# A change to a kernel

A Trainium2 kernel in Tile. Each change is traced through the code before it is run; then its result is given, and at the end why.

## The inputs

From the reference program:

~~~python
D_MODEL = 1024
BATCH = 1
SEQ = 1024
DEPTH = 1
DEC_BATCH = 1
DEC_SEQ = 32
PAST_LEN = 2048
CHUNK = 64
A_HEADS = 16
A_KV_HEADS = 2
A_HEAD_DIM = 64
A_GROUP = A_HEADS // A_KV_HEADS
WINDOW = 128
WIN_CHUNKS = WINDOW // CHUNK
A_Q_W = A_HEADS * A_HEAD_DIM
A_KV_W = A_KV_HEADS * A_HEAD_DIM
NUM_BUCKETS = 32
MAX_DISTANCE = 128
B_HEADS = 8
B_KEY_DIM = 128
B_VAL_DIM = D_MODEL // B_HEADS
B_KEY_W = B_HEADS * B_KEY_DIM
B_VAL_W = B_HEADS * B_VAL_DIM
D_FF = 2816
CONV_W = 3
PLE_DIM = 256
EPS = 1e-6
NEG_INF = -1e30
_SPLIT_SIZES = (A_Q_W, A_KV_W, A_KV_W, B_KEY_W, B_KEY_W, B_VAL_W, B_VAL_W, D_MODEL, D_MODEL)
IN_COLS = sum(_SPLIT_SIZES)
SPLIT_POINTS = tuple(int(s) for s in np.cumsum(_SPLIT_SIZES)[:-1])
kernel_name = "hybrid_swa_hgrn2_convffn_stream_step"
_drawn_inputs = setup_inputs
def setup_inputs(seed: int = 0) -> dict:
    key = jax.random.key(seed)
    ks = jax.random.split(key, 32)
    f32 = jnp.float32
    def nrm(k, shape, scale):
        return jax.random.normal(k, shape, f32) * scale
    def gain(k, shape):
        return 1.0 + 0.05 * jax.random.normal(k, shape, f32)
    w_cache = min(WINDOW, PAST_LEN)
    return {
        "x_prompt": nrm(ks[0], (BATCH, SEQ, D_MODEL), 1.0),
        "x_sample": nrm(ks[1], (DEC_BATCH, DEC_SEQ, D_MODEL), 1.0),
        "cache_win_k": nrm(ks[2], (DEPTH, DEC_BATCH, w_cache, A_KV_HEADS, A_HEAD_DIM), 1.0),
        "cache_win_v": nrm(ks[3], (DEPTH, DEC_BATCH, w_cache, A_KV_HEADS, A_HEAD_DIM), 1.0),
        "state_hgrn": nrm(ks[4], (DEPTH, DEC_BATCH, B_HEADS, B_KEY_DIM, B_VAL_DIM), 0.5),
        "cache_ffn_conv": nrm(ks[5], (DEPTH, DEC_BATCH, CONV_W - 1, D_FF), 1.0),
        "p_prompt": nrm(ks[6], (DEPTH, BATCH, SEQ, PLE_DIM), 1.0),
        "p_sample": nrm(ks[7], (DEPTH, DEC_BATCH, DEC_SEQ, PLE_DIM), 1.0),
        "rel_bias_table": nrm(ks[8], (NUM_BUCKETS, A_HEADS), 0.5),
        "lb_logits": nrm(ks[9], (DEPTH + 1, B_KEY_W), 0.5),
        "g_pre_mix": gain(ks[10], (DEPTH, D_MODEL)),
        "w_in": nrm(ks[11], (DEPTH, D_MODEL, IN_COLS), D_MODEL ** -0.5),
        "attn_sinks": nrm(ks[12], (DEPTH, A_HEADS), 0.5),
        "g_hgrn_out": gain(ks[13], (DEPTH, B_VAL_DIM)),
        "w_br_a": nrm(ks[14], (DEPTH, A_Q_W, D_MODEL), A_Q_W ** -0.5),
        "w_br_b": nrm(ks[15], (DEPTH, B_VAL_W, D_MODEL), B_VAL_W ** -0.5),
        "w_out": nrm(ks[16], (DEPTH, D_MODEL, D_MODEL), D_MODEL ** -0.5),
        "g_post_mix": gain(ks[17], (DEPTH, D_MODEL)),
        "g_pre_ffn": gain(ks[18], (DEPTH, D_MODEL)),
        "w_up": nrm(ks[19], (DEPTH, D_MODEL, 2 * D_FF), D_MODEL ** -0.5),
        "w_conv": nrm(ks[20], (DEPTH, CONV_W, D_FF), CONV_W ** -0.5),
        "b_conv": nrm(ks[21], (DEPTH, D_FF), 0.02),
        "w_down": nrm(ks[22], (DEPTH, D_FF, D_MODEL), D_FF ** -0.5),
        "g_post_ffn": gain(ks[23], (DEPTH, D_MODEL)),
        "w_ple": nrm(ks[24], (DEPTH, PLE_DIM, D_MODEL), PLE_DIM ** -0.5),
        "w_ple_gate": nrm(ks[25], (DEPTH, D_MODEL, D_MODEL), D_MODEL ** -0.5),
    }
def setup_inputs(seed=0):
    import zlib
    import numpy as np
    out = dict(_drawn_inputs(seed))
    spreads = {}
    factors = {'attn_sinks': 8.0, 'b_conv': 4.99}
    for name, (base, spread) in spreads.items():
        noise = np.random.default_rng([zlib.crc32(name.encode()), seed]).standard_normal(out[name].shape)
        drawn = base * np.exp(spread * noise) if base else spread * noise
        out[name] = __import__('jax').numpy.asarray(drawn.astype(out[name].dtype))
    for name, factor in factors.items():
        out[name] = (out[name] * factor).astype(out[name].dtype)
    return out
~~~

## The kernel

This version passes the check below. Parts that the changes do not touch are left out, as marked.

~~~python
from contextlib import ExitStack
import numpy as np
import concourse.bass as bass
import concourse.tile as tile
from concourse import mybir
from concourse.masks import make_identity
from concourse._compat import with_exitstack
F32 = mybir.dt.float32
F32R = mybir.dt.float32r
I32 = mybir.dt.int32
AF = mybir.ActivationFunctionType
ALU = mybir.AluOpType
AX = mybir.AxisListType
P = 128
D = 1024
KT = 8
DFF = 2816
# ... lines 18 to 20 left out
T = 1056
GR = ((0, 384), (384, 384), (768, 288))
GMAX = 384
SO = 256
H = 264
G4 = tuple((H * g, H) for g in range(4))
M3 = 352
G3 = tuple((M3 * g, M3) for g in range(3))
T88 = ((0, 88), (88, 88), (176, 88))
T96 = ((0, P), (P, P), (2 * P, 96))
RUNS = ((-255, 15), (-90, 14), (-63, 13), (-45, 12), (-31, 11), (-22, 10), (-15, 9), (-11, 8),
        (-7, 7), (-6, 6), (-5, 5), (-4, 4), (-3, 3), (-2, 2), (-1, 1), (0, 0), (1, 17), (2, 18),
        (3, 19), (4, 20), (5, 21), (6, 22), (7, 23), (8, 24), (12, 25), (16, 26), (23, 27),
        (32, 28), (46, 29), (64, 30), (91, 31))
def bucket_rows():
    rows = np.zeros((32, 384), np.float32)
    for n, (lo, b) in enumerate(RUNS):
        hi = RUNS[n + 1][0] if n + 1 < len(RUNS) else 129
        rows[b, lo + 255:hi + 255] = 1.0
    return rows
def token_tiles(g):
    if g < 2:
        return ((0, P, False), (P, P, False), (2 * P, P, False))
    return ((0, P, False), (P, P, False), (SO, 32, True))
@with_exitstack
def layer_kernel(
    ctx: ExitStack, tc: tile.TileContext,
    x_prompt, x_sample, cache_win_k, cache_win_v, state_hgrn, cache_ffn_conv, p_prompt, p_sample,
    rel_bias_table, lb_logits, g_pre_mix, w_in, attn_sinks, g_hgrn_out, w_br_a, w_br_b, w_out,
    g_post_mix, g_pre_ffn, w_up, w_conv, b_conv, w_down, g_post_ffn, w_ple, w_ple_gate, buckets,
    y_prompt, y_sample, o_pk, o_pv, o_pstate, o_pconv, o_sk, o_sv, o_sstate, o_sconv,
):
    nc = tc.nc
    PSUM = bass.MemoryType.PSUM
    cp = ctx.enter_context(tc.tile_pool(name="cp", bufs=1, side="left"))
    wp = ctx.enter_context(tc.tile_pool(name="wp", bufs=1, side="left"))
    lctx = ExitStack()
    lp = lctx.enter_context(tc.tile_pool(name="lp", bufs=1, side="left"))
    dp = ctx.enter_context(tc.tile_pool(name="dp", bufs=1, space=bass.MemoryType.DRAM))
    n_names = [0]
    def nm(s):
        n_names[0] += 1
        return f"{s}_{n_names[0]}"
    def right(name, bufs=1):
        return tc.tile_pool(name=name, bufs=bufs, side="right", reuse_waits="tile")
    dma, gdma = nc.sync.dma_start, nc.gpsimd.dma_start
    V, S, G, E = nc.vector, nc.scalar, nc.gpsimd, nc.tensor
    def behind(*engines):
        st = ExitStack()
        for e in engines:
            ins = next(i for i in reversed(nc.cur_bb.bb.instructions) if i.engine == e.engine)
            st.enter_context(tc.issue_after(ins))
        return st
    ident = cp.tile([P, P], F32, name="ident")
    make_identity(nc, ident)
    ones = cp.tile([P, 1], F32, name="ones")
    V.memset(ones[:], 1.0)
    cmask = cp.tile([P, P], I32, name="cmask")
    gvec = cp.tile([P, 49], F32, name="gvec")
    cvec = cp.tile([P, 88], F32, name="cvec")
    cach = cp.tile([P, 44], F32, name="cach")
    g_pre, g_post, g_ffn, g_pffn = gvec[:, 0:8], gvec[:, 8:16], gvec[:, 16:24], gvec[:, 24:32]
    c0 = cp.tile([P, 8], F32, name="c0")
    c1 = cp.tile([P, 8], F32, name="c1")
    mc1 = cp.tile([P, 8], F32, name="mc1")
    gph = cp.tile([P, 8], F32, name="gph")
    ghh = cp.tile([P, 1], F32, name="ghh")
    nsink = cp.tile([P, 16], F32, name="nsink")
    tails = cp.tile([P, 2, 2, NF], F32, name="tails")
    rb_d = dp.tile([16, 24, 384], F32, name="rb_d")
    ya_d = [dp.tile([P, T], F32, name=f"ya_d{i}") for i in range(8)]
    yb_d = [dp.tile([P, T], F32, name=f"yb_d{i}") for i in range(8)]
    ta_d = [dp.tile([P, T], F32, name=f"ta_d{i}") for i in range(8)]
    tb_d = [dp.tile([P, T], F32, name=f"tb_d{i}") for i in range(8)]
    mx_d = [dp.tile([P, T], F32, name=f"mx_d{i}") for i in range(8)]
    xt_d = dp.tile([P, 8, T], F32, name="xt_d")
    h_d = [dp.tile([P, 4, 384], F32, name=f"h_d{a}") for a in range(2)]
    t_d = [dp.tile([P, 4, 384], F32, name=f"t_d{j}") for j in range(4)]
    x1_d = dp.tile([P, 8, T], F32, name="x1_d")
    ple_d = dp.tile([P, 8, T], F32, name="ple_d")
# ... lines 101 to 107 stand in the diff
        n = GR[g][1]
        ts = [lp.tile([P, 4, n], F32R, tag=f"{part}{g}{a}", name=nm(part)) for a in range(2)]
        return [ts[k // 4][:, k % 4, :] for k in range(8)]
    def rows_cols(src, r0, c, n, kt):
        return src[0, r0:r0 + kt * P, c:c + n].rearrange("(k p) c -> p k c", p=P), kt, n
    def in_cols(c):
        return rows_cols(w_in, 0, c, P, KT)
    plan = [in_cols(1024), in_cols(1152), in_cols(0)]
    GA = [in_cols(5376 + c * P) for c in range(8)]
    GB = [in_cols(6400 + c * P) for c in range(8)]
    GB_AT = (0, 3, 7)
    for i in range(8):
        plan.append(GA[i])
        if i in GB_AT:
            plan.append(GB[GB_AT.index(i)])
        if i < 7:
            plan.append(in_cols((i + 1) * P))
    plan.append(GB[3])
    n_first = len(plan)
    plan += GB[4:]
    plan += [rows_cols(w_br_a, 0, c * P, P, KT) for c in range(8)]
    plan += [rows_cols(w_br_b, 0, c * P, P, KT) for c in range(8)]
    plan += [rows_cols(w_out, 0, c * P, P, KT) for c in (*range(8), *range(8))]
    n_mix = len(plan)
    plan += [rows_cols(w_ple_gate, 0, c * P, P, KT) for c in (4, 5, 0, 1, 2, 3, 6, 7)]
    limit = [n_first]
    raws, ready, used = [], [], [0]
    def load_raw():
        src, kt, n = plan[len(raws)]
        raws.append(wp.tile([P, kt, n], F32, tag="wr", name=nm("wr"), bufs=2))
        dma(raws[-1][:], src)
    def load_next(at=None):
        _, kt, n = plan[len(ready)]
        if len(raws) == len(ready):
            load_raw()
        raw = raws[len(ready)]
        if at is None:
            hi = wp.tile([P, kt, n], F32R, tag="wb", name=nm("wh"), bufs=8)
            lo = wp.tile([P, kt, n], F32R, tag="wb", name=nm("wl"), bufs=8)
        else:
            hi, lo = at[:, 0], at[:, 1]
        if hi_on[0] == "act":
            S.copy(hi[:], raw[:])
        else:
            V.tensor_copy(hi[:], raw[:])
        V.tensor_tensor(lo[:], raw[:], hi[:].bitcast(F32), op=ALU.subtract)
        ready.append((hi, lo))
    hi_on = ["act"]
    def next_w(ahead=2):
        while len(ready) < min(limit[0], used[0] + 1 + ahead):
            load_next()
        used[0] += 1
        return ready[used[0] - 1]
    def product(ps, w, wsl, xh, xl, ks, first=True, last=True):
        for n, (kw, kx) in enumerate(ks):
            wh, wl = w[0][:, kw, wsl], w[1][:, kw, wsl]
            a, b = xh[kx], xl[kx]
            E.matmul(ps, wh, a, start=first and n == 0, stop=False)
            E.matmul(ps, wh, b, start=False, stop=False)
            E.matmul(ps, wl, a, start=False, stop=last and n == len(ks) - 1)
    ALL = slice(0, P)
    KS = tuple((k, k) for k in range(KT))
    def rsqrt(pool, out, v, n):
        bits = pool.tile([P, n], I32, tag="rsb", name=nm("rsb"), bufs=2)
        t = pool.tile([P, n], F32, tag="rst", name=nm("rst"), bufs=2)
        V.tensor_scalar(bits[:], v.bitcast(I32), 1, None, op0=ALU.logical_shift_right)
        V.tensor_scalar(bits[:], bits[:], -1.0, float(0x5F3759DF), op0=ALU.mult, op1=ALU.add)
        y = bits[:].bitcast(F32)
        for _ in range(3):
            V.scalar_tensor_tensor(t[:], y, -0.5, y, op0=ALU.mult, op1=ALU.mult)
            V.tensor_tensor(t[:], t[:], v, op=ALU.mult)
            V.scalar_tensor_tensor(out, t[:], 1.5, y, op0=ALU.add, op1=ALU.mult)
            y = out
    def split(hi, lo, src, scale=None):
        if scale is None:
            S.copy(hi, src)
            V.tensor_tensor(lo, src, hi.bitcast(F32), op=ALU.subtract)
        else:
            S.mul(hi, src, scale)
            V.scalar_tensor_tensor(lo, src, scale, hi.bitcast(F32), op0=ALU.mult, op1=ALU.subtract)
# ... lines 188 to 238 left out
    def norm_rows(rs, tiles, out):
        n = sum(m_ for _, m_ in tiles)
        t = tr_bank()
        for i, (c, m_) in enumerate(tiles):
# ... lines 243 to 248 left out
    with right("ap") as ap:
# ... lines 250 to 252 left out
        def k_parts(src, c, n):
            for i in range(2):
# ... lines 255 to 258 left out
                V.tensor_tensor(K2[i][a, c:c + n], src[a], K1[i][a, c:c + n].bitcast(F32),
                                op=ALU.subtract)
                V.tensor_copy(K2[i][z, c:c + n], K2[i][a, c:c + n].bitcast(F32))
        def v_parts(src, rows, n):
            s = src.rearrange("p (g d) -> p g d", g=2)
            S.copy(Vs[:rows, n, :, 0, :], s)
            V.tensor_tensor(Vs[:rows, n, :, 1, :], s, Vs[:rows, n, :, 0, :].bitcast(F32),
                            op=ALU.subtract)
# ... lines 267 to 286 left out
        def v_out(g, b):
# ... lines 288 to 299 left out
            for i, tile_ in enumerate(token_tiles(g)):
# ... lines 301 to 317 left out
        def q_out(i):
            def out(g, b):
# ... lines 320 to 322 left out
                if g == 2:
                    G.memset(qa[:, n:384].bitcast(F32), 0.0)
                    G.memset(qb[:, n:384].bitcast(F32), 0.0)
                S.mul(qa[0:64, :n], b[0:64, :n], -0.125)
                V.scalar_tensor_tensor(qa[64:128, :n], b[0:64, :n], -0.125, qa[0:64, :n].bitcast(F32),
                                       op0=ALU.mult, op1=ALU.subtract)
                S.mul(qb[64:128, :n], b[64:128, :n], -0.125)
                V.scalar_tensor_tensor(qb[0:64, :n], b[64:128, :n], -0.125,
                                       qb[64:128, :n].bitcast(F32), op0=ALU.mult, op1=ALU.subtract)
# ... lines 332 to 334 left out
        def bias_load(i):
# ... lines 336 to 341 left out
            G.memset(bias[0:64, :, 192:256], BIG)
            G.memset(bias[64:128, :, 0:64], BIG)
# ... lines 344 to 351 left out
        def scores(i, j):
# ... lines 353 to 357 left out
            for h, q in enumerate(qs[i, g]):
# ... lines 359 to 363 left out
            G.tensor_copy(sc[:m_, :, e_], nsink[:m_, 2 * i:2 * i + 2])
# ... lines 365 to 377 left out
        def turn(i, j):
# ... lines 379 to 383 left out
            for a, (_, kc, kn) in enumerate(tl):
# ... lines 385 to 389 left out
            else:
                sl = [(kn, slice(a * 256, a * 256 + 2 * m_)) for a, (_, _, kn) in enumerate(tl)]
# ... lines 392 to 395 left out
        def values(i, js):
# ... lines 397 to 399 left out
            for x, j in enumerate(js):
# ... lines 401 to 403 left out
                for a, (vt_, _, kn) in enumerate(tl):
# ... lines 405 to 418 left out
        def h_sums(k):
# ... lines 420 to 423 left out
            for part, t in zip(h_d, (La, Lb)):
                gdma(part[:, k, :], t[1][k].bitcast(F32))
            V.tensor_tensor(b11, b11, b12, op=ALU.subtract)
            V.tensor_tensor(b12, b12, b22, op=ALU.subtract)
            V.tensor_tensor(b22, b22, b11, op=ALU.add)
            V.tensor_tensor(b21, b21, b22, op=ALU.subtract)
            for j, b in enumerate((b22, b12, b11, b21)):
                gdma(t_d[j][:, k, :], b)
        with tc.tile_pool(name="np", bufs=1, side="right", reuse_waits="tile") as np_:
# ... lines 433 to 435 left out
            def stat_group(g, xt):
# ... lines 437 to 440 left out
                for n, (t, rows) in enumerate(xt):
# ... lines 442 to 446 left out
            def x_cols(g, xt, k):
                n_ = GR[g][1]
                b = tr_bank()
                for n, (t, rows) in enumerate(xt):
# ... lines 451 to 467 left out
            def vector_rows():
# ... lines 469 to 471 left out
                for r, a, n in ((0, g_post_mix, 8), (8, g_pre_ffn, 8), (16, g_post_ffn, 8),
                                (24, lb_logits, 16)):
                    gdma(gv[r:r + n], a.rearrange("o (r p) -> (o r) p", p=P))
                gdma(gv[40:41], g_hgrn_out)
                cv = np_.tile([88, P], F32, name="cvrows")
                gdma(cv[0:66], w_conv[0].rearrange("j (r p) -> (j r) p", p=P))
                gdma(cv[66:88], b_conv.rearrange("o (r p) -> (o r) p", p=P))
                cr = np_.tile([44, P], F32, name="crows")
                gdma(cr[:], cache_ffn_conv[0, 0].rearrange("j (r p) -> (j r) p", p=P))
# ... lines 481 to 486 left out
            def derived():
# ... lines 488 to 491 left out
                V.tensor_tensor(e[:, 0, :], l0, m[:], op=ALU.subtract)
                V.tensor_tensor(e[:, 1, :], l1, m[:], op=ALU.subtract)
# ... lines 494 to 503 left out
                G.memset(cm[:], -1.0)
                G.affine_select(out=cm[:], in_=cm[:], pattern=[[1, P]], compare_op=ALU.is_ge,
                                fill=0.0, base=0, channel_multiplier=-1)
                V.tensor_copy(cmask[:], cm[:])
                gdma(nsink[:], attn_sinks.to_broadcast([P, 16]))
                V.tensor_scalar(nsink[:], nsink[:], -1.0, None, op0=ALU.mult)
            def bias_rows():
                tb = np_.tile([32, 16], F32, name="tb")
                oh = np_.tile([32, 384], F32, name="oh")
                gdma(tb[:], rel_bias_table)
                gdma(oh[:], buckets)
# ... lines 515 to 527 left out
            xcs = [[x_cols(0, xt[0], k) for k in range(KT)], [], []]
            rs.append(stat_group(0, xt[0]))
            vectors(rows[:1])
            ws += [next_w(0) for _ in range(2)]
            rb.append(rows_of(0, rs[0]))
            banks = [[mm_bank() for _ in range(3)], [s_bank(), s_bank(), o_bank()]]
            for m in range(3 * KT + 1):
                g, k = m // KT, m % KT
                if m < 3 * KT:
# ... lines 537 to 546 left out
                if m == KT + 1:
                    vectors(rows[1:])
                    bias_rows()
                if m >= 1:
                    g, k = (m - 1) // KT, (m - 1) % KT
                    if g == 2 and k == 0:
                        banks.append([mm_bank() for _ in range(3)])
                    for w, b in zip(ws, banks[g]):
                        product(b[:, :GR[g][1]], w, ALL, La[g], Lb[g], KS[k:k + 1], k == 0, k == KT - 1)
                if m == KT + 3:
                    for b, out in zip(banks[0], outs):
                        out(0, b)
                if m == 2 * KT:
# ... lines 560 to 568 left out
        for i in range(8):
# ... lines 570 to 576 left out
            if i == 0:
                bias_load(0)
                for m, f in enumerate(v_rows + [cache_parts] + k_rows, 2):
# ... lines 580 to 599 left out
        TH.append(tp.tile([P, 4, 384], F32R, name=f"TH{j}"))
        TL.append(tp.tile([P, 4, 384], F32R, name=f"TL{j}"))
        dma(TL[j][:].bitcast(F32), t_d[j][:])
    def t_split(j):
        for k in (0, 2):
            src = TL[j][:, k:k + 2, :].bitcast(F32)
            S.copy(TH[j][:, k:k + 2, :], src)
            V.tensor_tensor(TL[j][:, k:k + 2, :], src, TH[j][:, k:k + 2, :].bitcast(F32),
                            op=ALU.subtract)
# ... lines 609 to 621 left out
    def b_raw(u):
        raw_b[u] = []
        for c in BU[u]:
            t = wp.tile([P, KT, P], F32, tag="wb" if u % 2 else "wr", name=nm("wu"),
# ... lines 626 to 628 left out
    def b_parts(u):
        f1, f2 = raw_b.pop(u)
        ss = wp.tile([P, KT, P], F32, tag="wb", name=nm("sa"), bufs=8)
        s1, s3 = ss[:, 0:4, :], ss[:, 4:8, :]
        a11, a12, a21, a22 = f1[:, 0:4, :], f1[:, 4:8, :], f2[:, 0:4, :], f2[:, 4:8, :]
        def parts(src):
            t = wp.tile([P, 2, 4, P], F32R, tag="wb", name=nm("wt"), bufs=8)
            S.copy(t[:, 0], src)
            V.tensor_tensor(t[:, 1], src, t[:, 0].bitcast(F32), op=ALU.subtract)
            ready_b.append(t)
        parts(a11)
        V.tensor_tensor(s1, a21, a22, op=ALU.add)
        V.tensor_tensor(s3, a11, a21, op=ALU.add)
        V.tensor_tensor(a11, a11, s1, op=ALU.add)
        yield
        parts(a11)
        yield
        parts(a12)
        V.tensor_tensor(a12, a12, a11, op=ALU.add)
        yield
        for src in (s3, s1, a21, a22, a12):
            parts(src)
            yield
# ... lines 652 to 674 left out
    with right("bp") as bp:
# ... lines 676 to 680 left out
        G.memset(resets[:], 1.0)
        G.memset(resets[:].rearrange("p (b c) -> p b c", c=64)[:, :, 0:1], 0.0)
        HD = [{} for _ in range(8)]
        ahead_b = 3
        def unit_pieces(u, f1_dest, f1, f2_dest, f2):
# ... lines 686 to 709 left out
            def e2():
                c["U2"] = f1_dest()
                V.tensor_tensor(c["U2"], c["s1c"][:], b("Y"), op=ALU.subtract)
            def e5():
                c["U3"] = f2_dest(1)
                V.tensor_tensor(c["U3"], b("Y"), c["s1c"][:], op=ALU.subtract)
            def e6():
                V.tensor_tensor(c["U3"], c["U3"], b("Z"), op=ALU.subtract)
                f2(1, c["U3"])
            def e8():
                d = f2_dest(0)
                V.tensor_tensor(d, b("Y"), c["s1c"][:], op=ALU.subtract)
                f2(0, d)
            def e10():
                V.tensor_tensor(c["U2"], c["U2"], b("Z"), op=ALU.add)
                f1(1, c["U2"])
            def g1a():
                c["G"] = bank(pb, "G", 1)
                cl("G", 0, True)()
            def g2a():
                c["G"] = bank(pb, "G", 1)
                cl("G", 5, True)()
            return [(st("X", 0, True), e0), (g1a, None), (st("Y", 1, True), e2),
                    (st("X", 2), lambda: f1(0, b("X"))), (cl("G", 2), lambda: f1(2, b("G", 288))),
                    (st("Y", 3), e5), (st("Z", 4, True), e6), (g2a, None), (st("Y", 6), e8),
                    (cl("G", 6), lambda: f2(2, b("G", 288))), (st("Z", 7), e10)]
# ... lines 736 to 762 left out
        def v_turn(h, g):
# ... lines 764 to 767 left out
            for i, (c, m_, smp) in enumerate(token_tiles(g)):
# ... lines 769 to 780 left out
        def factors(h, g):
# ... lines 782 to 790 left out
            V.tensor_tensor(d1[:, :e_].rearrange("p (a b) -> p a b", b=64), c3,
                            c3[:, :, 32:33].to_broadcast([P, 2 * nt, 64]), op=ALU.subtract)
            if g == 2:
                V.tensor_scalar(d1[:, e_:n], cb_[:, e_:n], cb_[:, SO + 16:SO + 17], None,
                                op0=ALU.subtract)
# ... lines 796 to 800 left out
            V.tensor_tensor(q3[:, :, P:192], c4[:, :, 1, :],
                            c4[:, :, 0, 32:33].to_broadcast([P, nt, 64]), op=ALU.subtract)
            c2 = cb_[:, :e_].rearrange("p (t c) -> p t c", c=P)
            V.tensor_tensor(ke[:, :e_].rearrange("p (t c) -> p t c", c=P),
                            c2[:, :, P - 1:P].to_broadcast([P, nt, P]), c2, op=ALU.subtract)
            if g == 2:
                V.tensor_scalar(ke[:, e_:n], cb_[:, e_:n], cb_[:, n - 1:n], -1.0, op0=ALU.subtract,
# ... lines 808 to 827 left out
        def k_turn(h, g):
# ... lines 829 to 832 left out
            for i, (c, m_, smp) in enumerate(token_tiles(g)):
# ... lines 834 to 845 left out
                d["S"] = bp.tile([P, P], F32, tag="S", name=nm("S"), bufs=3)
# ... lines 847 to 865 left out
            new = bp.tile([P, P], F32, tag="S", name=nm("S"), bufs=3)
# ... lines 867 to 903 left out
        def group_out(h, g):
# ... lines 905 to 908 left out
            for i, (c, m_, smp) in enumerate(token_tiles(g)):
# ... lines 910 to 922 left out
        for h in range(8):
# ... lines 924 to 940 left out
            for g, m in enumerate((12, 13, 15) if last else (16, 18, 21)):
# ... lines 942 to 953 left out
        for m, (run, ev) in enumerate(pieces):
# ... lines 955 to 966 left out
    def page(pool, n, shape, name):
        return pool.tile(shape, F32R, tag=f"pg{n}", name=nm(name))
    def columns8(pool, n, name):
        t = page(pool, n, [P, 8, H], name)
# ... lines 971 to 979 left out
    with right("mp") as mp:
# ... lines 981 to 989 left out
        lq = ctx.enter_context(
            tc.tile_pool(name="lq", bufs=1, side="left", reuse_waits="tile"))
        pt = ctx.enter_context(
            tc.tile_pool(name="pt", bufs=1, space=PSUM, reuse_waits="tile"))
        qctx = ExitStack()
        pq = qctx.enter_context(
            tc.tile_pool(name="pq", bufs=1, space=PSUM, reuse_waits="tile"))
# ... lines 997 to 1004 left out
        Ya = [columns8(lq, 2 * g, "Ya") for g in range(4)]
        Yb = [columns8(lq, 2 * g + 1, "Yb") for g in range(4)]
        for c in range(8):
            w = next_w()
            for g, (o, n) in enumerate(G4):
# ... lines 1010 to 1013 left out
                gdma(mx_d[c][:, o:o + n], ta[:])
# ... lines 1015 to 1035 left out
        for c in range(8):
# ... lines 1037 to 1039 left out
            for g, (o, n) in enumerate(G4):
# ... lines 1041 to 1048 left out
    def norm_sums(pool, sq, tiles, scale):
# ... lines 1050 to 1053 left out
        for i, (c, m_) in enumerate(tiles):
# ... lines 1055 to 1060 left out
    z = [page(lq, g, [P, 8, H], "z") for g in range(4)]
# ... lines 1062 to 1069 left out
    x1q = [[None, None] for _ in range(4)]
# ... lines 1071 to 1079 left out
    def x_load(g):
        if g > 1:
            t = page(lq, g - 2, [P, 8, H], "x")[:].bitcast(F32)
            x1q[g] = [t[:, 0:4, :], t[:, 4:8, :]]
            for i in range(2):
                gdma(x1q[g][i], xt_d[:, 4 * i:4 * i + 4, H * g:H * g + H])
            return
        for i in range(2):
            x1q[g][i] = oz.tile([P, 4, H], F32, tag="x4", name=nm("x4"), bufs=3)
            gdma(x1q[g][i][:], xt_d[:, 4 * i:4 * i + 4, H * g:H * g + H])
    def sums88(t, g, sq):
        for i in range(3):
            o = t[:88, 3 * (g % 2) + i:3 * (g % 2) + i + 1]
            for k, q in enumerate(sq):
                E.matmul(o, q[:, 88 * i:88 * i + 88], ones[:], start=k == 0, stop=k == len(sq) - 1)
    def pair_norm(p, scale, t=None, wait=False):
        sums = t is None
        t = t or tr_bank()
        v = fo.tile([P, 6], F32, tag="nv", name=nm("nv"), bufs=2)
        rs = fo.tile([P, 6], F32, tag="nr", name=nm("nr"), bufs=2)
        V.memset(v[:], 1.0)
        for g in (2 * p, 2 * p + 1) if sums else ():
            sums88(t, g, [sqz[g]])
        V.tensor_scalar(v[:88], t[:88, 0:6], scale, EPS, op0=ALU.mult, op1=ALU.add)
        rsqrt(fo, rs[:], v[:], 6)
        def rows():
            for h in range(2):
                o = H * (2 * p + h)
                norm_rows(rs[:, 3 * h:3 * h + 3], T88, rbT[:, o:o + H])
        if sums and not wait:
            rows()
        return rows
    def x1_half(g, i):
        zz = z[g][:, 4 * i:4 * i + 4, :].bitcast(F32)
        x = x1q[g][i]
        rb = rbT[:, H * g:H * g + H].unsqueeze(1).to_broadcast([P, 4, H])
        V.tensor_tensor(zz, zz, rb, op=ALU.mult)
        V.tensor_tensor(x[:], x[:], zz, op=ALU.add)
    def x1_scale(g, i):
        x = x1q[g][i]
        gdma(x1_d[:, 4 * i:4 * i + 4, H * g:H * g + H], x[:])
        for k in range(4):
            zz, gk = z[g][:, 4 * i + k, :].bitcast(F32), g_ffn[:, 4 * i + k:4 * i + k + 1]
            if g > 1 and i:
                V.tensor_scalar(zz, x[:, k, :], gk, None, op0=ALU.mult)
            else:
                S.mul(zz, x[:, k, :], gk)
    def x1_part(g):
        for i in range(2):
            x1_half(g, i)
        for i in range(2):
            x1_scale(g, i)
    def x1_squares(g):
        for i in range(2):
            x = x1q[g][i]
            S.activation(x[:], x[:], AF.Square)
            V.tensor_tensor(x[:, 0:2, :], x[:, 0:2, :], x[:, 2:4, :], op=ALU.add)
            if i == 0:
                sqz[g] = fo.tile([P, H], F32, tag=f"sqz{g}", name=nm("sq1"))
                V.tensor_tensor(sqz[g][:], x[:, 0, :], x[:, 1, :], op=ALU.add)
            else:
                V.tensor_tensor(x[:, 0, :], x[:, 0, :], x[:, 1, :], op=ALU.add)
                V.tensor_tensor(sqz[g][:], sqz[g][:], x[:, 0, :], op=ALU.add)
    def build_ops(p):
        def at(j):
            s = where[p][j]
            ops[p][j] = page(lq if s[0] == "l" else rp, s[1], [P, 2, 4, H], "op")
            return ops[p][j]
        q0, q1 = z[2 * p], z[2 * p + 1]
        b11, b21 = q0[:, 0:4, :].bitcast(F32), q0[:, 4:8, :].bitcast(F32)
        b12, b22 = q1[:, 0:4, :].bitcast(F32), q1[:, 4:8, :].bitcast(F32)
        def part(j, src):
            t = at(j)
            S.copy(t[:, 0], src)
            V.tensor_tensor(t[:, 1], src, t[:, 0].bitcast(F32), op=ALU.subtract)
        part(0, b11)
        yield
        V.tensor_tensor(b11, b11, b12, op=ALU.subtract)
        V.tensor_tensor(b12, b12, b22, op=ALU.subtract)
        yield
        part(6, b22)
        V.tensor_tensor(b22, b22, b11, op=ALU.add)
        part(1, b22)
        yield
        part(2, b21)
        V.tensor_tensor(b21, b21, b22, op=ALU.subtract)
        yield
        part(3, b12)
        yield
        part(4, b11)
        yield
        part(5, b21)
        yield
# ... lines 1173 to 1212 stand in the diff
            t = page(lq, 7 - c, [P, 2, 2, 512], "ew")
            S.copy(t[:, 0], raw[:])
            V.tensor_tensor(t[:, 1], raw[:], t[:, 0].bitcast(F32), op=ALU.subtract)
            gdma(pw_d[c][:], t[:].bitcast(F32))
            yield
    def ple_weights(c):
        t = [wp.tile([P, 2, 512], F32R, tag="wb", name=nm("wh"), bufs=8) for _ in range(2)]
        for a in range(2):
            dma(t[a][:].bitcast(F32), pw_d[c][:, a])
        ple_w.append(t)
    ple_w, pT = [], {}
    def p_load(g):
        xs = oz.tile([P, 2, 2, H], F32R, tag="pc", name=nm("pc"), bufs=2)
        dma(xs[:].bitcast(F32), pc_d[g][:])
        pT[g] = xs
    n_ple = [0]
    def ple_tile():
        n = n_ple[0]
        n_ple[0] += 1
        if n not in (0, 2, 4, 5):
            return oz.tile([P, 4, H], F32, tag="x4", name=nm("ple"), bufs=3)[:]
        if n % 4 == 0:
            n_ple.append(page(rp, 7, [P, 2, 4, H], "ple")[:].bitcast(F32))
        return n_ple[-1][:, n // 2 % 2 if n < 4 else n % 2]
    def ple_product(g, between):
        xs = pT.pop(g)
        for c in range(8):
            if 8 * g + c in (28, 31):
                t = wp.tile([P, KT, P], F32, tag="wr", name=nm("ple"), bufs=2)[:]
                t = t.rearrange("p a b -> p (a b)")[:, 0:3 * H].rearrange("p (c h) -> p c h", c=3)
            elif c % 4 == 0:
                t = ple_tile()
            b = block(ple_w[c // 4], slice((c % 4) * P, (c % 4 + 1) * P),
                      [xs[:, 0, k, :] for k in range(2)], [xs[:, 1, k, :] for k in range(2)],
                      ((0, 0), (1, 1)), H)
            last = g == 3 and c > 3
            S.copy(t[:, c % 4 if not last or c < 7 else 0, :], b[:, :H])
            if last:
                if c > 5:
                    n = 3 if c == 6 else 1
                    dma(ple_d[:, c - n + 1:c + 1, H * g:H * g + H], t[:, 0:n])
            elif c % 4 == 3:
                (gdma if g < 2 else dma)(ple_d[:, c - 3:c + 1, H * g:H * g + H], t)
            for f in between.get(8 * g + c, ()):
                f()
    raw_w, ready_w = {}, []
    def unit_raw(u):
        pool, tag = (wp, "wr") if u % 2 == 0 else (fp, "wx")
        t = []
        for h in (0, DFF):
            t.append(pool.tile([P, KT, P], F32, tag=tag, name=nm("wu"), bufs=2))
            dma(t[-1][:], rows_cols(w_up, 0, h + u * P, P, KT)[0])
        raw_w[u] = t
    def unit_parts(u):
        f1, f2 = raw_w.pop(u)
        s1 = wp.tile([P, 4, P], F32, tag="wb", name=nm("sa"), bufs=8)[:]
        a11, a12, a21, a22 = f1[:, 0:4, :], f1[:, 4:8, :], f2[:, 0:4, :], f2[:, 4:8, :]
        def parts(src):
            t = wp.tile([P, 2, 4, P], F32R, tag="wb", name=nm("wt"), bufs=8)
# ... lines 1272 to 1278 stand in the diff
        adder.tensor_tensor(a11, a11, s1, op=ALU.add)
        yield
        parts(a11)
        yield
        parts(a12)
        adder.tensor_tensor(a12, a12, a11, op=ALU.add)
        yield
        parts(a21)
        yield
        parts(s1)
        yield
        parts(a22)
        yield
        parts(a12)
        yield
    AHEAD = 3
    n_parts, gens = [0], {}
# ... lines 1296 to 1307 stand in the diff
                if u not in raw_w:
                    unit_raw(u)
                gens[u] = unit_parts(u)
            next(gens[u])
            if i == 3 and u + 1 < NF:
                unit_raw(u + 1)
            n_parts[0] += 1
    x_load(0)
    early_ = early_parts()
    for p in range(2):
        for c in range(8):
            w = next_w(2)
            if p and c == 6:
                for a in range(2):
                    ple_weights(a)
            for g in (2 * p, 2 * p + 1):
                z_out(c, g, block(w, ALL, Ra[g], Rb[g], KS, H))
                if (p, c, g) == (1, 1, 2):
# ... lines 1326 to 1332 stand in the diff
            if c == 0:
                rows0 = pair_norm(0, 0.25 / D, wait=True)
            if c == 1:
                x1_part(0)
                x1_squares(0)
                x_load(1)
                x1_part(1)
                op0 = build_ops(0)
            if 2 <= c < 7:
                for _ in range(2 if c == 2 else 1):
                    next(op0)
            if c == 4:
                x1_squares(1)
                p_load(0)
                p_load(1)
            if c == 6:
                for _ in op0:
                    pass
                x_load(2)
                x_load(3)
    between, rows1 = {}, []
    def then(n, f, *a):
        between.setdefault(n, []).append(lambda: f(*a))
    def norm_start(p, scale):
        with behind(E):
            rows1.append(pair_norm(p, scale, wait=True))
    def norm_end():
        with behind(E):
            rows1.pop(0)()
    op1 = build_ops(1)
    then(1, norm_start, 1, 0.25 / D)
    then(6, norm_end)
    then(10, norm_start, 0, 1.0 / D)
    then(15, norm_end)
    for a in range(4):
        then(8 + a, x1_half, 2 + a // 2, a % 2)
        then(13 + 2 * a, x1_scale, 2 + a // 2, a % 2)
    then(7, p_load, 2)
    then(15, p_load, 3)
    then(10, prepare, 0)
    then(18, prepare, 1)
    then(16, next, op1)
    then(21, next, op1)
    then(23, next, op1)
    then(26, prepare, 2)
    for g in range(4):
        ple_product(g, between)
    octx.close()
    fctx = ExitStack()
    fp = fctx.enter_context(right("fp"))
    qctx.close()
    pf = ctx.enter_context(tc.tile_pool(name="pf", bufs=1, space=PSUM, reuse_waits="tile"))
    us0 = fp.tile([P, T + 2], F32, tag="a", name="us0", bufs=2)[:, 0:T]
    Sp = page(rp, 7, [P, 4, 2, H], "Sp")
    s1c, U2, nU3, t12 = (Sp[:, i].bitcast(F32) for i in range(4))
    rb4 = rbT[:].rearrange("p (a h c) -> p a h c", a=2, h=2)
    def ff_tail(f, ab, u, out):
        w0, w1, w2 = (cvec[:, j * NF + f:j * NF + f + 1] for j in range(3))
        bc = cvec[:, 3 * NF + f:3 * NF + f + 1]
        n = T + 2
        a = fp.tile([P, T + 2], F32, tag="a", name=nm("a"), bufs=2)
        S.activation(a[:], ab[:, 0:n], AF.Identity, scale=w0, bias=bc)
        V.scalar_tensor_tensor(a[:], ab[:, 1:1 + n], w1, a[:], op0=ALU.mult, op1=ALU.add)
        V.scalar_tensor_tensor(a[:], ab[:, 2:2 + n], w2, a[:], op0=ALU.mult, op1=ALU.add)
        S.activation(a[:], a[:], AF.Gelu_apprx_tanh)
        S.copy(tails[:, 0, :, f], ab[:, 1024:1026])
        S.copy(tails[:, 1, :, f], ab[:, 1058:1060])
        V.tensor_tensor(u, u, rbT[:], op=ALU.mult)
        V.tensor_tensor(out[:, 0:1024], a[:, 0:1024], u[:, 0:1024], op=ALU.mult)
        V.tensor_tensor(out[:, 1024:T], a[:, 1026:1058], u[:, 1024:T], op=ALU.mult)
        return a
    kept = {}
    def halves(t):
        return t.rearrange("p (a h c) -> p a h c", a=2, h=2)
    def to_td(i, k, src):
        dma(td[i][k // 4][:, :, k % 4, :], src)
    def add_td(i, k, src):
        gdma(td[i][k // 4][:, :, k % 4, :], src, accum_op=ALU.add)
    def down_parts(f, a, ab, out):
        k, o4 = f // 2, halves(out)
# ... lines 1413 to 1451 left out
    def up_unit(u):
        X, Y, Z = (pf.tile([P, 2, 512], F32, tag="st", name=nm("st"), bufs=3) for _ in range(3))
        ab = fp.tile([P, 4 + T], F32, tag="ab", name=nm("ab"), bufs=2)
        G.memset(ab[:, 0:2], 0.0)
        G.tensor_copy(ab[:, 1026:1028], cach[:].rearrange("p (j f) -> p j f", j=2)[:, :, u])
# ... lines 1457 to 1473 left out
        def after(i, ps):
# ... lines 1475 to 1478 left out
            elif i == 1:
                V.tensor_tensor(U2[:, sl], s1c[:, sl], y, op=ALU.subtract)
# ... lines 1481 to 1483 left out
            elif i == 3:
                V.tensor_tensor(nU3[:, sl], y, s1c[:, sl], op=ALU.subtract)
            elif i == 4:
                V.tensor_tensor(us4[:, sl, 1, :], nU3[:, sl], zz, op=ALU.subtract)
            elif i == 5:
                V.tensor_tensor(us4[:, sl, 0, :], y, s1c[:, sl], op=ALU.subtract)
# ... lines 1490 to 1495 left out
        def done():
# ... lines 1497 to 1500 left out
            if u == 0:
                Up.append(page(lq, 2, [P, 2, T], "Up"))
# ... lines 1503 to 1506 left out
        early = ((0, X, True, (0,)), (6, Z, True, (7,)), (2, X, False, ()), (1, Y, True, (1,)),
                 (3, Y, False, (3, 8)), (4, Z, False, (4, 6)), (5, Y, False, (2, 5)))
        for ps, steps in (((0,), order), ((1,), early)) if u == 0 else (((0, 1), order),):
            for n, (i, t, first, then) in enumerate(steps):
# ... lines 1511 to 1533 left out
        return done
    SETS = (("l4", "r3", "l6", "r5", "l7", "r6"), ("r0", "l0", "r1", "l3", "r2", "l1"))
    def page_at(s, shape, name):
        return page(lq if s[0] == "l" else rp, s[1:], shape, name)
    def to_parts(t, n, raw=None):
        src = t[:, 1, 0:n, :].bitcast(F32) if raw is None else raw
        S.copy(t[:, 0, 0:n, :], src)
        V.tensor_tensor(t[:, 1, 0:n, :], src, t[:, 0, 0:n, :].bitcast(F32), op=ALU.subtract)
    X = {}
# ... lines 1543 to 1551 left out
    WS = ((A21, A22, ALU.add), (A11, A12, ALU.add), (A22,), (A11, A22, ALU.add),
          (A12, A22, ALU.subtract), (A21, A11, ALU.subtract), (A11,))
    NQ = 84
    W = {}
    def w_in_(q):
# ... lines 1557 to 1559 left out
        raw = W[q] = wp.tile([P, 2, 4, P], F32, tag=tag, name=nm("wq"), bufs={"wb": 8, "wr": 2}[tag])
        for a in range(len(WS[i]) // 2 + 1):
            r, h = WS[i][a]
            dma(raw[:, a, 0:n, :], dw[:, k0:k0 + n, r, h * 512 + c * P:h * 512 + c * P + P])
    def w_parts(q):
        i, n, raw = q // 12, KC[q % 3][1], W[q]
        t = W[q] = wp.tile([P, 2, 4, P], F32R, tag="wb", name=nm("wd"), bufs=8)
        src = raw[:, 0, 0:n, :]
        if len(WS[i]) > 1:
            with behind(V) if q < 3 else ExitStack():
                V.tensor_tensor(src, src, raw[:, 1, 0:n, :], op=WS[i][2])
# ... lines 1571 to 1636 left out
    def x2_pages(h):
        s = SETS[1 - h]
        a = [page_at(s[n], [P, 4, 2, H], "x2") for n in range(4)]
        xh[h] = [a[k // 4][:, k % 4] for k in range(KT)]
        xl[h] = [a[2 + k // 4][:, k % 4] for k in range(KT)]
# ... lines 1642 to 1653 left out
    def gate_next(at=None):
        load_next(None if at is None else page_at(at, [P, 2, KT, P], "gw"))
# ... lines 1656 to 1679 left out
    for i in range(7):
        for s, key in ACC_AT.get(i, ()):
            acc[key] = acc_page(s, "acc")
        for c in range(4):
            b = pf.tile([P, 2, 512], F32, tag="st", name=nm("st"), bufs=3)
            for j, (k0, n) in enumerate(KC):
# ... lines 1686 to 1736 left out
        S.activation(y, b, AF.Tanh, scale=0.5)
        V.scalar_tensor_tensor(y, y, 1.0, pl, op0=ALU.add, op1=ALU.mult)
        V.scalar_tensor_tensor(y, y, 0.5, a, op0=ALU.mult, op1=ALU.add)
# ... lines 1740 to 1748 left out
    def y_store(h, i0, m, fc):
        for a, b, t in y_spans(h):
            a_, b_ = max(a, i0), min(b, i0 + m)
            if a_ < b_:
                t += a_ - a
                dst = y_prompt[0, t:t + b_ - a_, fc] if t < 1024 else y_sample[0, t - 1024:t - 1024 + b_ - a_, fc]
                yield a_ - i0, b_ - i0, dst
# ... lines 1756 to 1802 left out
    gate_at = {c: g0 + n for n, c in enumerate((4, 5, 0, 1, 2, 3, 6, 7))}
    for h in range(2):
        for c in range(8):
# ... lines 1806 to 1818 left out
            for p in range(2):
                for k in range(KT):
# ... lines 1821 to 1823 left out
                    E.matmul(o, wl[:, k, :], a, start=False, stop=k == KT - 1)
# ... lines 1825 to 1848 left out
_INS = ['x_prompt', 'x_sample', 'cache_win_k', 'cache_win_v', 'state_hgrn', 'cache_ffn_conv',
        'p_prompt', 'p_sample', 'rel_bias_table', 'lb_logits', 'g_pre_mix', 'w_in', 'attn_sinks',
        'g_hgrn_out', 'w_br_a', 'w_br_b', 'w_out', 'g_post_mix', 'g_pre_ffn', 'w_up', 'w_conv',
# ... lines 1852 to 1855 left out
def build(shapes):
# ... lines 1857 to 1859 left out
    for i, shape in enumerate(_OUTS):
# ... lines 1861 to 1871 left out
~~~

## The check

Each version is built for the chip and then run in the instruction-level simulator with its race detector on. The run must end, and the outputs must be finite and agree with the reference within bounds. A version can fail by a data race, a semaphore race, a deadlock, NaN or inf, wrong values, a read of memory that it has not written, or a refusal by the build. The simulator fills memory that was never written with NaN and refuses most reads of bytes that still belong to an earlier tile. Tile gives a tile its slot at its first write; tiles of one tag take their slots in the order in which the code first writes them, while other ready work may be reordered; a deadlock over slots is found when the kernel is built.

## Change 1, to the kernel above

~~~diff
--- before.py
+++ after.py
@@ -101,7 +101,7 @@
     pc_d = [dp.tile([P, 2, 2, H], F32, name=f"pc_d{g}") for g in range(4)]
     KC = ((0, 4), (4, 4), (8, 3))
     td = [[dp.tile([P, 2, 4, H], F32, name=f"td{i}_{j}") for j in range(3)] for i in range(7)]
-    fw_d = [dp.tile([P, 2, 2, 4, P], F32, name=f"fw_d{i}") for i in range(4)]
+    fw_d = [[dp.tile([P, 2, 2, 4, P], F32, name=f"fw_d{u}{i}") for i in range(4)] for u in range(2)]
     pw_d = [dp.tile([P, 2, 2, 512], F32, name=f"pw_d{i}") for i in range(2)]
     dw = w_down[0].rearrange("(m r p) c -> p m r c", r=2, p=P)
     def ltile(part, g):
@@ -1173,40 +1173,41 @@
     def early(n, shape):
         return lq.tile(shape, F32, tag=f"pg{n}", name=nm("early"))
     def early_parts():
-        raw = early(4, [P, 2, KT, P])
-        for a, h in enumerate((0, DFF)):
-            dma(raw[:, a], rows_cols(w_up, 0, h, P, KT)[0])
-        yield
-        f1, f2 = raw[:, 0], raw[:, 1]
-        s1 = early(5, [P, 4, P])[:]
-        a11, a12, a21, a22 = f1[:, 0:4, :], f1[:, 4:8, :], f2[:, 0:4, :], f2[:, 4:8, :]
-        done = [0]
-        def parts(src):
-            n = done[0]
-            if n % 2 == 0:
-                done.append(page(lq, 6 + n // 2 % 2, [P, 2, 2, 4, P], "ew"))
-            t = done[-1][:, n % 2]
-            S.copy(t[:, 0], src)
-            V.tensor_tensor(t[:, 1], src, t[:, 0].bitcast(F32), op=ALU.subtract)
-            if n % 2 or n == 6:
-                gdma(fw_d[n // 2][:, 0:n % 2 + 1], done[-1][:, 0:n % 2 + 1].bitcast(F32))
-            done[0] += 1
-        parts(a11)
-        V.tensor_tensor(s1, a21, a22, op=ALU.add)
-        yield
-        V.tensor_tensor(a21, a11, a21, op=ALU.add)
-        V.tensor_tensor(a11, a11, s1, op=ALU.add)
-        parts(a11)
-        yield
-        parts(a12)
-        V.tensor_tensor(a12, a12, a11, op=ALU.add)
-        yield
-        parts(a21)
-        parts(s1)
-        yield
-        parts(a22)
-        parts(a12)
-        yield
+        for u in range(2):
+            raw = early(4, [P, 2, KT, P])
+            for a, h in enumerate((0, DFF)):
+                dma(raw[:, a], rows_cols(w_up, 0, h + u * P, P, KT)[0])
+            yield
+            f1, f2 = raw[:, 0], raw[:, 1]
+            s1 = early(5, [P, 4, P])[:]
+            a11, a12, a21, a22 = f1[:, 0:4, :], f1[:, 4:8, :], f2[:, 0:4, :], f2[:, 4:8, :]
+            done = [0]
+            def parts(src):
+                n = done[0]
+                if n % 2 == 0:
+                    done.append(page(lq, 6 + (n // 2 + 4 * u) % 2, [P, 2, 2, 4, P], "ew"))
+                t = done[-1][:, n % 2]
+                S.copy(t[:, 0], src)
+                V.tensor_tensor(t[:, 1], src, t[:, 0].bitcast(F32), op=ALU.subtract)
+                if n % 2 or n == 6:
+                    gdma(fw_d[u][n // 2][:, 0:n % 2 + 1], done[-1][:, 0:n % 2 + 1].bitcast(F32))
+                done[0] += 1
+            parts(a11)
+            V.tensor_tensor(s1, a21, a22, op=ALU.add)
+            yield
+            V.tensor_tensor(a21, a11, a21, op=ALU.add)
+            V.tensor_tensor(a11, a11, s1, op=ALU.add)
+            parts(a11)
+            yield
+            parts(a12)
+            V.tensor_tensor(a12, a12, a11, op=ALU.add)
+            yield
+            parts(a21)
+            parts(s1)
+            yield
+            parts(a22)
+            parts(a12)
+            yield
         for c in range(2):
             raw = early(4 + c, [P, 2, 512])
             dma(raw[:], rows_cols(w_ple, 0, c * 512, 512, 2)[0])
@@ -1272,7 +1273,7 @@
             S.copy(t[:, 0], src)
             V.tensor_tensor(t[:, 1], src, t[:, 0].bitcast(F32), op=ALU.subtract)
             ready_w.append(t)
-        adder = V if u < 2 else G
+        adder = G
         parts(a11)
         adder.tensor_tensor(s1, a21, a22, op=ALU.add)
         adder.tensor_tensor(a21, a11, a21, op=ALU.add)
@@ -1296,12 +1297,12 @@
     def prepare(n):
         while n_parts[0] < min(n + 1, 7 * NF):
             u, i = divmod(n_parts[0], 7)
-            if u == 0:
+            if u < 2:
                 t = wp.tile([P, 2, 4, P], F32R, tag="wb", name=nm("wt"), bufs=8)
-                dma(t[:].bitcast(F32), fw_d[i // 2][:, i % 2])
+                dma(t[:].bitcast(F32), fw_d[u][i // 2][:, i % 2])
                 ready_w.append(t)
-                if i == 3:
-                    unit_raw(1)
+                if u == 1 and i == 3:
+                    unit_raw(2)
                 n_parts[0] += 1
                 continue
             if i == 0:
@@ -1326,7 +1327,7 @@
                     with behind(E):
                         rows0()
             if p == 0:
-                for _ in range((1, 1, 1, 2, 2, 1, 0, 0)[c]):
+                for _ in range((2, 2, 2, 2, 2, 2, 1, 0)[c]):
                     with behind(V):
                         next(early_)
                 continue
~~~

### Trace

1. The diff, hunk by hunk.
   - `fw_d` grows from 4 DRAM tiles to a 2 by 4 nest, named `fw_d{u}{i}`.
   - `early_parts` wraps the old unit body in `for u in range(2)`. It touches tags `pg4` (raw), `pg5` (s1), `pg6` and `pg7` ("ew"), columns `h + u * P` of `w_up`, and `fw_d[u]`. The `w_ple` loop that writes `pw_d[c]` stays after it.
   - `adder` becomes `G` for every unit.
   - `prepare` reads `fw_d[u]` for units 0 and 1, and calls `unit_raw(2)` at u = 1, i = 3 instead of `unit_raw(1)`.
   - The table of `next(early_)` calls at p = 0 becomes `(2, 2, 2, 2, 2, 2, 1, 0)`.

2. `fw_d` names and indices. For u = 0 and 1 and i = 0..3 the names run from `fw_d00` to `fw_d13`, all distinct. The writer `gdma(fw_d[u][n // 2][:, 0:n % 2 + 1], ...)` fires at n = 1, 3, 5 and 6, so it fills indices 0, 1 and 2 in full and index 3 in half 0 only. The reader takes `fw_d[u][i // 2][:, i % 2]` with i = 0..6. Its last read is index 3, half 0. Every half that is read has a writer, provided the generator gets that far.

3. Shapes and columns. `rows_cols(w_up, 0, h + u * P, P, KT)` gives columns 0..127 and 2816..2943 for u = 0, then 128..255 and 2944..3071 for u = 1. These are the columns that `unit_raw(1)` used to take. `raw` is [P, 2, 8, 128] F32, 8 KiB per partition, the same tile as before on the same tag.

4. Does the closure mix units? `parts` reads `u` and `done`, and both are rebound only when the next unit starts. All seven calls of a unit precede that. For u = 0 the pages at n = 0, 2, 4, 6 are 6, 7, 6, 7. For u = 1, (n // 2 + 4) % 2 gives 6, 7, 6, 7 again. `done[-1]` is read after `append`, and at n = 0 the page is appended before use.

5. Can the repeated tags deadlock? Unit 1's `raw` on `pg4` needs unit 0's `raw` released. Its last reader is `parts(a12)` at the end of unit 0, which is traced before unit 1's `dma`. Unit 1's `s1` on `pg5` needs the old `s1` gone, last read by `parts(s1)`, also earlier in the trace. Each old "ew" page ends with its `gdma` store, traced before the page two places on. Each wait therefore points backwards. The `behind(V)` edges point at instructions already in the block.

6. Unit arithmetic. With a11..a22, `s1 = a21 + a22`, `a21 = a11 + a21`, `a11 = a11 + s1`, `a12 = a12 + a11`. The part order is a11, new a11, a12, new a21, s1, a22, new a12. `unit_parts` computes and emits the same values in the same order. Unit 1 may thus come from `fw_d[1]` without a change of layout.

7. `adder = G`. The operands are SBUF tiles `f1`, `f2` and `s1` in F32. The Trainium skill (GPSIMD Engine Reference) bars that engine from PSUM only, and has elementwise add there. After the change `unit_parts` is reached only for u of 2 or more, where the old line already chose `G`. This line alters nothing that runs.

8. `prepare`. Parts 0..6 take unit 0 and parts 7..13 take unit 1. At part 10 (u = 1, i = 3) `unit_raw(2)` uses `wp` tag "wr", since 2 is even. At part 14, i = 0, `2 in raw_w` holds and `gens[2]` is made. At its i = 3, `unit_raw(3)` uses `fp` tag "wx". Before `fp` exists only `prepare(0)`, `prepare(1)` and `prepare(2)` run, which reach parts 0..2 and need no `fp`. "wb" takes one tile per part, as for unit 0.

9. Does the new call table match the generator? The yields are counted first in the old code. One follows the raw load, one follows `V.tensor_tensor(s1, ...)`, one follows the second `parts(a11)`, one follows `a12`, one follows `parts(s1)`, one follows `parts(a12)`: 6. The `w_ple` loop yields once per c, after `gdma(pw_d[c][:], ...)`: 2. The total is 8, and the old table 1+1+1+2+2+1+0+0 is also 8.

10. In the new code the unit part yields 6 * 2 = 12 times, plus 2 for `w_ple`, so 14. The new table is 2+2+2+2+2+2+1+0 = 13. By trips:
    - c = 0 makes calls 1 and 2: the loads of unit 0 and its first part.
    - c = 2 makes calls 5 and 6, ending unit 0.
    - c = 3 makes calls 7 and 8, opening unit 1.
    - c = 5 makes calls 11 and 12, ending unit 1.
    - c = 6 makes call 13: `raw = early(4, ...)`, the page `7 - 0`, and `gdma(pw_d[0][:], ...)`.
    - c = 7 makes none.
    Each call runs up to a yield, so call 13 stops right after the store of `pw_d[0]`.

11. Is the fourteenth step taken elsewhere? `early_ = early_parts()` is made once. `next(early_)` stands only under `if p == 0`, before `continue`. The p = 1 path, printed through `x_load(3)`, advances `op0` alone. The `then(...)` list advances `op1` and `prepare`. From there to `ple_product` all lines are printed, and nothing drains `early_`. The body for c = 1, which alone writes `pw_d[1]`, is never traced.

12. Who reads `pw_d[1]`? At p = 1, c = 6 the code runs `for a in range(2): ple_weights(a)`. `ple_weights(1)` issues `dma(t[a][:].bitcast(F32), pw_d[c][:, a])` with c = 1, for both halves. That is a DRAM tile of its own name, `pw_d1`, with no writer in the printed code. It is a plain fault on every schedule. Its values would be used by `ple_w[c // 4]` for c = 4..7, in every group, and end in `ple_d`.

13. Remaining place: does `fw_d[1]` come complete? Call 12 passes the store at n = 6, so yes. Only `pw_d[1]` is missing.

14. Weighing. The unit 1 data, its pages and the `unit_raw(2)` shift all close. The call table falls one short of 14, and that fault does not depend on timing. NaN in outputs would follow from the same bytes, but the read of `pw_d[1]` comes before any product. The forecast is a failure at that read of memory never written.

Verdict before the run: it reads memory that it has not written, or goes out of bounds (chance of passing: 3 in 100).

### Result

The version produced NaN or inf.

~~~text
NonfiniteError: pw_d1_168 has 131072 nan elements, 100%
~~~

## Trying a fix

Steps 10 to 12 found this fault: the table sums to 13 against 14 yields. `pw_d1_168` is `pw_d[1]`; 131072 is 128 * 2 * 512, one half `pw_d[c][:, a]` as `ple_weights(1)` reads it, and 100% fits a store that was never traced.

~~~diff
--- before.py
+++ after.py
@@ -1328,5 +1328,5 @@
                         rows0()
             if p == 0:
-                for _ in range((2, 2, 2, 2, 2, 2, 1, 0)[c]):
+                for _ in range((2, 2, 2, 2, 2, 2, 1, 1)[c]):
                     with behind(V):
                         next(early_)
~~~

The table now sums to 14, so the call at `c` = 7 runs the second `w_ple` body and stores `pw_d[1]` before `ple_weights(1)` is traced at `p` = 1, `c` = 6. That body takes `pg5` and `pg6` again, after their last uses and before `build_ops(0)`. What remains is a fault in left-out lines that the NaN read hid, such as the use of `ready_w`; this looks unlikely. Chance of passing: 93 in 100.

The patched version passed the check.

The run confirms that the fourteenth call was all that this check lacked; the patched version was not run on a chip. The patch cures the fault: the body for c = 1 is traced, and its store of `pw_d[1]` precedes the reader. It adds one call on the trip c = 7 and gives up no part of the change. The entry for c = 6 would be another place for that call.

## Why change 1 failed

The deciding rule comes from the code: a generator body runs only as far as its `next` calls take it. The NaN fill comes from the statement of the check. Before the change the table made 8 calls for 8 yields, which protected the reader in `ple_weights`.

A chip would be harmed too (not run): by the code nothing stores those DRAM bytes, so columns 512 to 1023 of the `w_ple` product would use leftover data.

The trace in hindsight. The forecast was right as to the fault: the read of the unwritten `pw_d[1]`. The check reported it through the NaN fill, as a nonfinite read of that tile. Steps 9 and 10 decided it by the count of yields against calls, step 11 found no other printed line that advances `early_`, and step 12 named the reader.

The patched version keeps the `fw_d` nest, the repeated page tags, `adder = G` and `unit_raw(2)`, so its pass settles the questions of steps 2 to 8 for the simulator. The trace named no second fault, and the run showed none.

To carry over. When a generator driven by a fixed table of `next` calls, or that table, is changed, recount its yields against the sum of the table, and find what any segment left untraced was to write and who reads it.
